# A change to a kernel

A Trainium2 kernel in Tile. Each change is traced through the code before it is run; then its result is given, and at the end why.

## The inputs

From the reference program:

~~~python
D_MODEL = 1024
BATCH = 1
SEQ = 1024
DEPTH = 1
D_MIX = D_MODEL
D_SSM = D_MIX // 2
SSM_GROUP = 16
N_SSM_GROUPS = D_SSM // SSM_GROUP
SSM_STATE = 64
N_DIR = 2
D_FOURIER = D_MIX - D_SSM
N_FOURIER_HEADS = 4
FOURIER_HEAD_DIM = D_FOURIER // N_FOURIER_HEADS
D_FF = 2816
CONV_WIDTH = 3
RMS_EPS = 1e-6
DT_MIN = 1e-3
DT_MAX = 1e-1
kernel_name = "hymba_style_s5_fnet_convffn_encoder"
_drawn_inputs = setup_inputs
def setup_inputs(seed: int = 0) -> dict:
    key = jax.random.key(seed)
    ks = jax.random.split(key, 24)
    f32 = jnp.float32
    G, P, H = N_SSM_GROUPS, SSM_STATE, SSM_GROUP
    def nrm(k, shape, scale):
        return jax.random.normal(k, shape, f32) * scale
    x = jax.random.normal(ks[0], (BATCH, SEQ, D_MODEL), f32)
    g_mix = 1.0 + nrm(ks[1], (DEPTH, D_MODEL), 0.02)
    w_in = nrm(ks[2], (DEPTH, D_MODEL, D_MIX), D_MODEL ** -0.5)
    ssm_lam_re = -0.5 * jnp.exp(nrm(ks[3], (DEPTH, N_DIR, G, P), 0.05))
    n_idx = jnp.arange(P, dtype=f32)
    ssm_lam_im = math.pi * n_idx + nrm(ks[4], (DEPTH, N_DIR, G, P), 0.01)
    ssm_log_dt = jax.random.uniform(ks[5], (DEPTH, N_DIR, G), f32,
                                    math.log(DT_MIN), math.log(DT_MAX))
    b_scale = (2.0 * H) ** -0.5
    ssm_b_re = nrm(ks[6], (DEPTH, N_DIR, G, P, H), b_scale)
    ssm_b_im = nrm(ks[7], (DEPTH, N_DIR, G, P, H), b_scale)
    c_scale = P ** -0.5
    ssm_c_re = nrm(ks[8], (DEPTH, N_DIR, G, H, P), c_scale)
    ssm_c_im = nrm(ks[9], (DEPTH, N_DIR, G, H, P), c_scale)
    ssm_d = nrm(ks[10], (DEPTH, D_SSM), 1.0)
    w_glu = nrm(ks[11], (DEPTH, D_SSM, D_SSM), D_SSM ** -0.5)
    b_glu = nrm(ks[12], (DEPTH, D_SSM), 0.02)
    w_fourier = nrm(ks[13], (DEPTH, N_FOURIER_HEADS, FOURIER_HEAD_DIM, FOURIER_HEAD_DIM),
                    FOURIER_HEAD_DIM ** -0.5)
    w_out = nrm(ks[14], (DEPTH, D_MIX, D_MODEL), D_MIX ** -0.5)
    g_ffn = 1.0 + nrm(ks[15], (DEPTH, D_MODEL), 0.02)
    w_up = nrm(ks[16], (DEPTH, D_MODEL, 2 * D_FF), D_MODEL ** -0.5)
    conv_w = nrm(ks[17], (DEPTH, CONV_WIDTH, 2 * D_FF), CONV_WIDTH ** -0.5)
    conv_b = nrm(ks[18], (DEPTH, 2 * D_FF), 0.02)
    w_down = nrm(ks[19], (DEPTH, D_FF, D_MODEL), D_FF ** -0.5)
    g_final = 1.0 + nrm(ks[20], (D_MODEL,), 0.02)
    return {
        "x": x, "g_mix": g_mix, "w_in": w_in,
        "ssm_lam_re": ssm_lam_re, "ssm_lam_im": ssm_lam_im, "ssm_log_dt": ssm_log_dt,
        "ssm_b_re": ssm_b_re, "ssm_b_im": ssm_b_im, "ssm_c_re": ssm_c_re, "ssm_c_im": ssm_c_im,
        "ssm_d": ssm_d, "w_glu": w_glu, "b_glu": b_glu, "w_fourier": w_fourier,
        "w_out": w_out, "g_ffn": g_ffn, "w_up": w_up, "conv_w": conv_w, "conv_b": conv_b,
        "w_down": w_down, "g_final": g_final,
    }
def setup_inputs(seed=0):
    import zlib
    import numpy as np
    out = dict(_drawn_inputs(seed))
    spreads = {}
    factors = {'g_mix': 4.707,
     'ssm_lam_re': 8.0,
     'b_glu': 8.0,
     'g_ffn': 4.033,
     'conv_b': 4.046,
     'g_final': 2.95}
    for name, (base, spread) in spreads.items():
        noise = np.random.default_rng([zlib.crc32(name.encode()), seed]).standard_normal(out[name].shape)
        drawn = base * np.exp(spread * noise) if base else spread * noise
        out[name] = __import__('jax').numpy.asarray(drawn.astype(out[name].dtype))
    for name, factor in factors.items():
        out[name] = (out[name] * factor).astype(out[name].dtype)
    return out
~~~

## The kernel

This version passes the check below.

~~~python
import math
from contextlib import ExitStack
import numpy as np
import concourse.bass as bass
import concourse.tile as tile
from concourse import mybir
from concourse.masks import make_identity
from concourse._compat import with_exitstack
F32 = mybir.dt.float32
F32R = mybir.dt.float32r
I32 = mybir.dt.int32
BF16 = mybir.dt.bfloat16
AF = mybir.ActivationFunctionType
ALU = mybir.AluOpType
PSUM = bass.MemoryType.PSUM
DRAM = bass.MemoryType.DRAM
P = 128
L = 1024
D = 1024
NS = 8
NCH = 128
D_FF = 2816
NFF = D_FF // P
G = 32
EPS = 1e-6
MAGIC = 12582912.0
LA = 3
NBM = 4
NTM = 2
NWP = 5
NSPLIT = 9
NTAB = 1026
NT4 = 9
def bc(ap, axis, n):
    ap = ap.unsqueeze(axis)
    shape = list(ap.shape)
    shape[axis] = n
    return ap.broadcast_to(shape)
@with_exitstack
def encoder_block(
    ctx: ExitStack,
    tc: tile.TileContext,
    x, g_mix, w_in, lam_re, lam_im, log_dt, b_re, b_im, c_re, c_im,
    d_skip, w_glu, b_glu, w_four, w_out, g_ffn, w_up, conv_w, conv_b,
    w_down, g_final, hdft, dtab, alt, dmask, out,
    dbg=None,
):
    nc = tc.nc
    V, A, PE, GP = nc.vector, nc.scalar, nc.tensor, nc.gpsimd
    ps = ctx.enter_context(tc.tile_pool(name="ps", bufs=4, space=PSUM))
    dram = ctx.enter_context(tc.tile_pool(name="dram", bufs=1, space=DRAM))
    const = ctx.enter_context(tc.tile_pool(name="const", bufs=1))
    outer = ctx.enter_context(tc.tile_pool(name="outer", bufs=1))
    chain = {}
    last_mm = [None]
    def bank(name):
        return ps.tile([P, 512], F32, name=name, tag="bank_a")
    def bank2(name):
        return ps.tile([P, 512], F32, name=name, tag="bank_b")
    def after(ins, prev):
        tc.add_manual_dep(
            ins.ins, prev.ins.name,
            mybir.DependencyInfo(mybir.DependencyClass.NoSync, mybir.DependencyReason.DATA),
            reason="issue order",
        )
    def mm(o, lhsT, rhs, start, stop, key=None):
        i = PE.matmul(o, lhsT, rhs, start=start, stop=stop)
        last_mm[0] = i
        if key is not None:
            if key in chain:
                after(i, chain[key])
            chain[key] = i
        return i
    def t4(name, dt=F32, shape=(P, 1024)):
        return outer.tile(list(shape), dt, name=name, tag="t4", bufs=NT4)
    ident = const.tile([P, P], F32, name="ident")
    make_identity(nc, ident)
    def gbc(src, t, prev=None):
        i = nc.sync.dma_start(t, src.partition_broadcast(P))
        if prev is not None:
            after(i, prev)
        A.activation(t, t, AF.Copy, scale=-1.0 / 8192.0)
        return t
    def split(dst_hi, dst_lo, src):
        A.activation(dst_hi, src, AF.Copy)
        return V.tensor_sub(dst_lo, src, dst_hi.bitcast(F32))
    st_chain = []
    def st_load(i):
        if st_chain:
            after(i, st_chain[-1])
        st_chain.append(i)
    def load_split(src, a, name, w=None):
        st = outer.tile([P, 512], F32, name=name + "_st", tag="st", bufs=3)
        sv = st.rearrange("p (a b) -> p a b", a=a) if a > 1 else st
        st_load(nc.sync.dma_start(sv, src))
        if w is None:
            w = outer.tile([P, 2, 512], F32R, name=name, tag="wp", bufs=NWP)
        split(w[:, 0], w[:, 1], st)
        return w.rearrange("p t (a b) -> p t a b", a=a) if a > 1 else w
    def load_cols(src, c0, name):
        v = src[:, c0:c0 + P].rearrange("(k p) c -> p k c", p=P)
        return [load_split(v[:, 4 * i:4 * i + 4], 4, f"{name}_{i}") for i in range(2)]
    def rstd_of(ss, name):
        v = const.tile([P, 1], F32, name=name + "_v", tag="rs_v", bufs=2)
        V.tensor_scalar(v, ss, 1.0 / D, EPS, ALU.mult, ALU.add)
        y = const.tile([P, 1], F32, name=name + "_y", tag="rs_y", bufs=2)
        t = const.tile([P, 1], F32, name=name + "_t", tag="rs_t", bufs=2)
        V.tensor_scalar(y.bitcast(I32), v.bitcast(I32), -0.5, float(0x5F3759DF), ALU.mult, ALU.add)
        for c in (-3.0, -12.0, -768.0):
            V.scalar_tensor_tensor(t, y, v, y, ALU.mult, ALU.mult)
            V.scalar_tensor_tensor(y, t, c, y, ALU.add, ALU.mult)
        return y
    def normed(src, gb, name, alloc):
        ss = const.tile([P, 1], F32, name=name + "_ss", tag="ss", bufs=2)
        hg = alloc(name + "_hg")
        xs = alloc(name + "_xs")
        GP.tensor_mul(hg, src, gb)
        A.activation(xs, src, AF.Square, accum_out=ss)
        r = rstd_of(ss, name)
        return hg, xs, r
    def norm_transpose(src, gb, s, xh, xl, name, alloc):
        hg, xs, r = normed(src, gb, name, alloc)
        V.tensor_scalar(xs, hg, r, None, ALU.mult)
        return transposed(xs, s, xh, xl, name)
    def transposed(xs, s, xh, xl, name):
        for hf in range(2):
            pt = bank2(f"{name}_pt{hf}")
            for k in range(4):
                PE.transpose(pt[:, k * P:(k + 1) * P], xs[:, (4 * hf + k) * P:(4 * hf + k + 1) * P], ident)
            pv = pt.rearrange("p (k t) -> p k t", k=4)
            oh = xh[:, 4 * hf:4 * hf + 4, s * P:(s + 1) * P]
            ol = xl[:, 4 * hf:4 * hf + 4, s * P:(s + 1) * P]
            A.activation(oh, pv, AF.Copy)
            last = V.tensor_sub(ol, pv, oh.bitcast(F32))
        return last
    def proj(w, xh, xl, name, ns=(0, 1)):
        pp = {n: bank(f"{name}_{n}") for n in ns}
        for k in range(8):
            for wi, xx in ((0, xh), (0, xl), (1, xh)):
                for n in ns:
                    mm(pp[n], w[k // 4][:, wi, k % 4], xx[:, k, n * 512:(n + 1) * 512],
                       start=(k == 0 and wi == 0 and xx is xh), stop=(k == 7 and wi == 1))
        return pp
    xv = x[0].rearrange("(c s) d -> s c d", s=NS)
    ov = out.rearrange("o (c s) d -> (o s) c d", s=NS)
    s5 = tc.tile_pool(name="s5", bufs=1)
    sp = s5.__enter__()
    def q(name, shape=(P, G), dt=F32, tag="q", bufs=13):
        return sp.tile(list(shape), dt, name=name, tag=tag, bufs=bufs)
    def keep(name, shape=(P, G), dt=F32):
        return sp.tile(list(shape), dt, name=name)
    NG = 2
    NB = G // NG
    W = 130
    xh = outer.tile([P, 8, L], F32R, name="xh", tag="x32", bufs=2)
    xl = outer.tile([P, 8, L], F32R, name="xl", tag="x32", bufs=2)
    xrs = [t4(f"xr{s}") for s in range(NS)]
    nc.sync.dma_start(xrs[0], xv[0])
    gm = gbc(g_mix[0], t4("gm"))
    def norm1(s):
        xr = xrs[s]
        ss = const.tile([P, 1], F32, name=f"n1_{s}_ss", tag="ss", bufs=2)
        junk = q(f"n1_{s}_sq", (P, D), BF16, tag="t3", bufs=1)
        A.activation(junk, xr, AF.Square, accum_out=ss)
        r = rstd_of(ss, f"n1_{s}")
        if s == 0:
            V.scalar_tensor_tensor(xr, xr, r, gm, ALU.mult, ALU.mult)
        else:
            GP.tensor_mul(xr, xr, gm)
            A.activation(xr[:, 0:512], xr[:, 0:512], AF.Copy, scale=r)
            V.tensor_scalar(xr[:, 512:1024], xr[:, 512:1024], r, None, ALU.mult)
        transposed(xr, s, xh, xl, f"n1_{s}")
    for s in range(1, 4):
        nc.sync.dma_start(xrs[s], xv[s])
    for s in range(4):
        norm1(s)
    win = {}
    def load_win(ct):
        win[ct] = load_cols(w_in[0], ct * P, f"win{ct}")
    load_win(0)
    for s in range(4, NS):
        nc.sync.dma_start(xrs[s], xv[s])
    load_win(1)
    prow = outer.tile([G, 512], F32, name="prow", tag="st", bufs=3)[:, 0:384].rearrange("g (a n) -> g a n", a=3)
    nc.sync.dma_start(prow[:, 0].rearrange("g (d p) -> g d p", d=2), lam_re[0].rearrange("d g p -> g d p"))
    nc.sync.dma_start(prow[:, 1].rearrange("g (d p) -> g d p", d=2), lam_im[0].rearrange("d g p -> g d p"))
    ldt = sp.tile([G, 2], F32, name="ldt")
    nc.sync.dma_start(ldt, log_dt[0].rearrange("d g -> g d"))
    rawb = keep("rawb", (P, NB, 2, NG, 16))
    rawc = keep("rawc", (P, NB, 2, NG, 16))
    for i, src in enumerate((b_re, b_im)):
        rt = outer.tile([P, 512], F32, name=f"rawb{i}_st", tag="st", bufs=3)
        for d in range(2):
            nc.sync.dma_start(rt[d * 64:(d + 1) * 64].rearrange("p (g h) -> p g h", g=G),
                              src[0, d].rearrange("g p h -> p g h"))
        A.activation(rawb[:, :, i].rearrange("p b g h -> p b (g h)"), rt.rearrange("p (b n) -> p b n", b=NB), AF.Copy)
    for s in range(4, NS):
        norm1(s)
    V.tensor_copy(prow[:, 2].rearrange("g (d p) -> g d p", d=2), bc(ldt, 2, 64))
    pp = bank2("pp")
    for i in range(3):
        PE.transpose(pp[:, i * G:(i + 1) * G], prow[:, i], ident[:G, :G])
    prm = keep("prm", (P, 3, G))
    V.tensor_copy(prm.rearrange("p a g -> p (a g)"), pp[:, :3 * G])
    lre, lim = prm[:, 0], prm[:, 1]
    for i, src in enumerate((c_re, c_im)):
        rt = outer.tile([P, 512], F32, name=f"rawc{i}_st", tag="st", bufs=3)
        rv = rt.rearrange("p (c d n) -> p c d n", c=4, d=2)
        for d in range(2):
            nc.sync.dma_start(rv[:, :, d], src[0, d].rearrange("(c g) h n -> (g h) c n", c=4))
        pb = bank2(f"praw{i}")
        for c in range(4):
            PE.transpose(pb[:, c * P:(c + 1) * P], rv[:, c].rearrange("p d n -> p (d n)"), ident)
        A.activation(rawc[:, :, i].rearrange("p b g h -> p b (g h)"), pb.rearrange("p (b n) -> p b n", b=NB),
                     AF.Copy, scale=(-1.0 if i else 1.0))
    def exp_acc(z, name):
        zc = q(name + "_zc")
        V.tensor_scalar(zc, z, -104.0, 100.0, ALU.max, ALU.min)
        n = q(name + "_n")
        V.tensor_scalar(n, zc, 1.4426950408889634, MAGIC, ALU.mult, ALU.add)
        V.tensor_scalar(n, n, MAGIC, None, ALU.subtract)
        r = q(name + "_r")
        V.scalar_tensor_tensor(r, n, -0.693145751953125, zc, ALU.mult, ALU.add)
        V.scalar_tensor_tensor(r, n, -1.42860682030941723212e-6, r, ALU.mult, ALU.add)
        p = q(name + "_p")
        V.tensor_scalar(p, r, 1.0 / 5040.0, None, ALU.mult)
        for k in (6, 5, 4, 3, 2, 1):
            V.scalar_tensor_tensor(p, p, 1.0 / math.factorial(k), r, ALU.add, ALU.mult)
        V.tensor_scalar(n, n, -127.0, 128.0, ALU.max, ALU.min)
        e = q(name + "_e", dt=I32)
        V.tensor_scalar(e, n, 127.0, 8388608.0, ALU.add, ALU.mult)
        V.scalar_tensor_tensor(p, p, 1.0, e.bitcast(F32), ALU.add, ALU.mult)
        return p
    dt = exp_acc(prm[:, 2], "dt")
    av = q("av")
    V.tensor_mul(av, lre, dt)
    th = q("th")
    V.tensor_mul(th, lim, dt)
    er = exp_acc(av, "er")
    kk = q("kk")
    V.tensor_scalar(kk, th, 1.0 / math.pi, MAGIC, ALU.mult, ALU.add)
    V.tensor_scalar(kk, kk, MAGIC, None, ALU.subtract)
    rr = q("rr")
    V.scalar_tensor_tensor(rr, kk, -3.140625, th, ALU.mult, ALU.add)
    V.scalar_tensor_tensor(rr, kk, -9.67502593994140625e-4, rr, ALU.mult, ALU.add)
    V.scalar_tensor_tensor(rr, kk, -1.509957990978376432e-7, rr, ALU.mult, ALU.add)
    hk = q("hk")
    V.tensor_scalar(hk, kk, 0.5, None, ALU.mult)
    hr = q("hr")
    V.tensor_scalar(hr, hk, MAGIC, None, ALU.add)
    V.tensor_scalar(hr, hr, MAGIC, None, ALU.subtract)
    V.tensor_sub(hk, hk, hr)
    V.tensor_mul(hk, hk, hk)
    sg = q("sg")
    V.tensor_scalar(sg, hk, -8.0, 1.0, ALU.mult, ALU.add)
    zz = q("zz")
    V.tensor_mul(zz, rr, rr)
    sn = q("sn")
    V.tensor_scalar(sn, zz, 1.0 / math.factorial(13), None, ALU.mult)
    for k in (11, 9, 7, 5, 3):
        c = (1.0 if k % 4 == 1 else -1.0) / math.factorial(k)
        V.scalar_tensor_tensor(sn, sn, c, zz, ALU.add, ALU.mult)
    V.scalar_tensor_tensor(sn, sn, 1.0, rr, ALU.add, ALU.mult)
    V.tensor_mul(sn, sn, sg)
    cs = q("cs")
    V.tensor_scalar(cs, zz, -1.0 / math.factorial(14), None, ALU.mult)
    for k in (12, 10, 8, 6, 4, 2):
        c = (1.0 if k % 4 == 0 else -1.0) / math.factorial(k)
        V.scalar_tensor_tensor(cs, cs, c, zz, ALU.add, ALU.mult)
    V.scalar_tensor_tensor(cs, cs, 1.0, sg, ALU.add, ALU.mult)
    pw = t4("pw", shape=(P, 4, 8, G))
    pwr, pwi, ta, tb = (pw[:, i] for i in range(4))
    V.tensor_mul(pwr[:, 0], er, cs)
    V.tensor_mul(pwi[:, 0], er, sn)
    def cmul(eng, outr, outi, ar, ai, br_, bi_, ta, tb):
        eng.tensor_mul(ta, ar, br_)
        eng.tensor_mul(tb, ai, bi_)
        eng.tensor_sub(outr, ta, tb)
        eng.tensor_mul(ta, ar, bi_)
        eng.tensor_mul(tb, ai, br_)
        eng.tensor_add(outi, ta, tb)
    for n in (1, 2, 4):
        cmul(V, pwr[:, n:2 * n], pwi[:, n:2 * n], pwr[:, 0:n], pwi[:, 0:n],
             bc(pwr[:, n - 1], 1, n), bc(pwi[:, n - 1], 1, n), ta[:, :n], tb[:, :n])
    den = q("den")
    V.tensor_mul(den, lre, lre)
    d2 = q("d2")
    V.tensor_mul(d2, lim, lim)
    V.tensor_add(den, den, d2)
    rec = q("rec")
    V.reciprocal(rec, den)
    V.tensor_mul(d2, den, rec)
    V.tensor_scalar(d2, d2, -1.0, 2.0, ALU.mult, ALU.add)
    V.tensor_mul(rec, rec, d2)
    qr = q("qr")
    V.tensor_mul(qr, lre, rec)
    qi = q("qi")
    V.scalar_tensor_tensor(qi, lim, -1.0, rec, ALU.mult, ALU.mult)
    lm1 = q("lm1")
    V.tensor_scalar(lm1, pwr[:, 0], -1.0, None, ALU.add)
    fr = q("fr")
    fi = q("fi")
    cmul(V, fr, fi, lm1, pwi[:, 0], qr, qi, ta[:, 0], tb[:, 0])
    r8 = keep("r8")
    V.tensor_mul(r8, er, er)
    V.tensor_mul(r8, r8, r8)
    V.tensor_mul(r8, r8, r8)
    ec, es = cs, sn
    for j in range(3):
        e2, s2 = q(f"e2_{j}"), q(f"s2_{j}")
        cmul(V, e2, s2, ec, es, ec, es, ta[:, 0], tb[:, 0])
        ec, es = e2, s2
    V.tensor_mul(ta[:, 0], ec, ec)
    V.tensor_mul(tb[:, 0], es, es)
    V.tensor_add(ta[:, 0], ta[:, 0], tb[:, 0])
    V.tensor_scalar(ta[:, 0], ta[:, 0], -0.5, 1.5, ALU.mult, ALU.add)
    V.tensor_mul(ec, ec, ta[:, 0])
    V.tensor_mul(es, es, ta[:, 0])
    ecn = q("ecn")
    V.tensor_scalar(ecn, es, -1.0, None, ALU.mult)
    gst = keep("gst", (P, 8, NB, 3, NG))
    pst = keep("pst", (P, 8, NB, 3, NG))
    w1t = keep("w1t", (P, NB, 2, NG, 16))
    w2t = keep("w2t", (P, NB, 3, NG, 8))
    def part(a, i):
        return a[:, :, :, i]
    def grp(a):
        return a.rearrange("p s (b g) -> p s b g", g=NG)
    def place(dst, src, fwd):
        for i in range(2):
            for half, r in ((slice(0, 64), fwd), (slice(64, 128), not fwd)):
                A.activation(part(dst, i)[half], grp(src[i][half, ::-1] if r else src[i][half]), AF.Copy)
    gt = t4("gt", shape=(P, 4, 8, G))
    gr_, gi_ = gt[:, 0], gt[:, 1]
    for o, f in ((gr_, fr), (gi_, fi)):
        V.tensor_copy(o[:, 0], f)
    cmul(V, gr_[:, 1:8], gi_[:, 1:8], pwr[:, 0:7], pwi[:, 0:7], bc(fr, 1, 7), bc(fi, 1, 7), gt[:, 2, 0:7], gt[:, 3, 0:7])
    place(gst, (gr_, gi_), True)
    pt_ = t4("pt", shape=(P, 4, 8, G))
    cmul(V, pt_[:, 0], pt_[:, 1], pwr, pwi, bc(ec, 1, 8), bc(ecn, 1, 8), pt_[:, 2], pt_[:, 3])
    place(pst, (pt_[:, 0], pt_[:, 1]), False)
    A.activation(part(gst, 2), part(gst, 0), AF.Copy)
    A.activation(part(pst, 2), part(pst, 0), AF.Copy)
    V.tensor_scalar(es[64:128], es[64:128], -1.0, None, ALU.mult)
    def pair(a):
        return a.rearrange("p (b g) -> p b g", g=NG)
    cur = (ec, es)
    for wt_, lv in ((w1t, 4), (w2t, 3)):
        wr, wi = wt_[:, :, 0], wt_[:, :, 1]
        GP.memset(wr[:, :, :, 0], 1.0)
        GP.memset(wi[:, :, :, 0], 0.0)
        for j in range(lv):
            n = 1 << j
            tw = q(f"tw{lv}_{j}", (P, 2, NB, NG, 8), tag="t3", bufs=1)
            cmul(GP, wr[:, :, :, n:2 * n], wi[:, :, :, n:2 * n], wr[:, :, :, :n], wi[:, :, :, :n],
                 bc(pair(cur[0]), 3, n), bc(pair(cur[1]), 3, n), tw[:, 0, :, :, :n], tw[:, 1, :, :, :n])
            nx = (q(f"wc_{lv}_{j}"), q(f"ws_{lv}_{j}"))
            cmul(V, nx[0], nx[1], cur[0], cur[1], cur[0], cur[1], ta[:, 1], tb[:, 1])
            cur = nx
    GP.tensor_copy(w2t[:, :, 2], w2t[:, :, 0])
    dmk = keep("dmk", (P, 16))
    nc.sync.dma_start(dmk[96:128], dmask)
    scd = keep("scd", (P, 2, NG, W))
    scr = keep("scr", (P, NG, W))
    cbr = keep("cbr", (P, 8, 2, 16))
    cbi = keep("cbi", (P, 8, 2, 16))
    for t in (scd, scr, cbr, cbi):
        GP.memset(t, 0.0)
    def w_in_tile(ct, ns=(0, 1)):
        if ct not in win:
            load_win(ct)
        return proj(win[ct], xh, xl, f"pin{ct}", ns)
    udr = dram.tile([512, NS, NCH], F32, name="udr")
    vts = [None] * 4
    uts = {}
    def w_in_u(ct, ns=(0, 1)):
        pa = w_in_tile(ct, ns)
        if ct not in uts:
            uts[ct] = t4(f"ut{ct}")
        for n in ns:
            A.activation(uts[ct][:, n * 512:(n + 1) * 512], pa[n], AF.Copy)
        if 1 in ns:
            nc.sync.dma_start(udr[ct * P:(ct + 1) * P].rearrange("a s c -> a (s c)"), uts[ct])
    def w_in_v(h):
        pa = w_in_tile(4 + h)
        vts[h] = t4(f"vt{h}")
        for n in range(2):
            A.activation(vts[h][:, n * 512:(n + 1) * 512], pa[n], AF.Copy)
    class Batch:
        pass
    bs = [Batch() for _ in range(NB)]
    cts = [Batch() for _ in range(4)]
    def load_u(ct):
        u = sp.tile([P, 8, NCH], F32, name=f"u{ct}", tag="u", bufs=2)
        for s in range(NS):
            nc.sync.dma_start(
                u[s * 16:(s + 1) * 16],
                udr[ct * P:(ct + 1) * P, s].rearrange("(g h) c -> h g c", h=16),
            )
        cts[ct].u = u
    def t2(name):
        return q(name, (P, 2 * NG * P), tag="t2", bufs=2)
    def prep_ct(ct):
        for dst, i in ((cbr, 0), (cbi, 1)):
            for d in range(2):
                hs = slice(64 * d, 64 * d + 64)
                GP.tensor_copy(
                    dst[hs, :, d].rearrange("p (b g) h -> p b g h", g=NG),
                    rawc[hs, 4 * ct:4 * ct + 4, i])
        cts[ct].kf = q(f"kf{ct}", (P, 8, 16), tag="kf", bufs=1)
        cts[ct].kb = q(f"kb{ct}", (P, 8, 16), tag="kb", bufs=1)
    def slots(a, b, swap=0):
        return bc(a[:, :, b, swap:swap + 2].rearrange("p s i g -> p (i g) s"), 3, 16)
    def heads(a, b):
        return bc(a[:, b].rearrange("p i g h -> p (i g) h"), 2, 8)
    def prep(b):
        c, ct, sb = bs[b], b // 4, b % 4
        if sb == 0:
            prep_ct(ct)
        bt = q(f"bt{b}", (P, 2, NG, 8, 16), tag="bt", bufs=1)
        for i, op in ((0, ALU.subtract), (1, ALU.add)):
            m = t2(f"b{b}_{i}").rearrange("p (n s h) -> p n s h", n=2 * NG, s=8)
            V.tensor_mul(m, slots(gst, b, i), heads(rawb, b))
            V.tensor_tensor(bt[:, i], m[:, 0:NG], m[:, NG:2 * NG], op)
        c.bm = q(f"bm{b}", (P, 2, NG, P), tag="bm", bufs=NBM)
        pt = bank2(f"pbm{b}")
        btv = bt.rearrange("p i g s h -> p (i g) (s h)")
        for n in range(2 * NG):
            PE.transpose(pt[:, n * P:(n + 1) * P], btv[:, n], ident)
        A.activation(c.bm.rearrange("p i g n -> p (i g n)"), pt, AF.Copy)
        pk = bank2(f"pk{b}")
        for g in range(NG):
            for i, cc in ((0, cbr), (1, cbi)):
                mm(pk[:, g * 32:(g + 1) * 32], btv[:, i * NG + g],
                   cc[:, NG * sb + g].rearrange("p d h -> p (d h)"), start=(i == 0), stop=(i == 1), key=f"pk{b}")
        pkv = pk[:, :NG * 32].rearrange("p (g d h) -> p g d h", g=NG, d=2)
        A.activation(cts[ct].kf[:, NG * sb:NG * sb + NG], pkv[:, :, 0], AF.Copy)
        A.activation(cts[ct].kb[:, NG * sb:NG * sb + NG], pkv[:, :, 1], AF.Copy)
        if sb == 3:
            toeplitz(ct)
    def toeplitz(ct):
        kf, kb = cts[ct].kf, cts[ct].kb
        dd = q(f"dd{ct}", (P, 8, 16), tag="dd", bufs=1)
        GP.memset(dd[96:128], 0.0)
        nc.sync.dma_start(dd[112:128], kb[0:16])
        ds_ = q(f"ds{ct}", (P, 8, 16), tag="ds", bufs=1)
        nc.sync.dma_start(ds_[96:128].rearrange("p g h -> p (g h)"), d_skip[0, ct * P:(ct + 1) * P].partition_broadcast(32))
        V.tensor_mul(ds_[96:128], ds_[96:128], bc(dmk[96:128], 1, 8))
        V.tensor_add(dd[96:128], dd[96:128], ds_[96:128])
        V.tensor_add(kf[96:128], kf[96:128], dd[96:128])
        kd = dram.tile([240, P], F32, name=f"kd{ct}")
        nc.sync.dma_start(kd[P:240], kb[16:P].rearrange("p g h -> p (g h)"))
        nc.sync.dma_start(kd[0:P], kf.rearrange("p g h -> p (g h)"))
        tm = q(f"tm{ct}", (P, 8, 8, 16), tag="tm", bufs=NTM)
        nc.sync.dma_start(tm[:, ::-1].rearrange("p t g h -> p t (g h)"),
                          bass.AP(kd.tensor, kd.offset, [[P, P], [16 * P, 8], [1, P]]))
        cts[ct].tm = tm
    def tables(b):
        c = bs[b]
        c.wt = q(f"wt{b}", (P, 2, NG, 8, 16), tag="wt", bufs=2)
        for i, op in ((0, ALU.subtract), (1, ALU.add)):
            m = q(f"w{b}_{i}", (P, 2 * NG, 8, 16), tag="t3", bufs=1)
            GP.tensor_mul(m, bc(w1t[:, b].rearrange("p i g n -> p (i g) n"), 2, 8),
                          bc(w2t[:, b, i:i + 2].rearrange("p i g n -> p (i g) n"), 3, 16))
            GP.tensor_tensor(c.wt[:, i], m[:, 0:NG], m[:, NG:2 * NG], op)
        c.cm = q(f"cm{b}", (P, 2, NG, 8, 16), tag="cm", bufs=2)
        for i in range(2):
            m = q(f"c{b}_{i}", (P, 2 * NG, 8, 16), tag="t3", bufs=1)
            GP.tensor_mul(m, slots(pst, b, i), heads(rawc, b))
            if i == 0:
                GP.tensor_add(c.cm[:, 0], m[:, 0:NG], m[:, NG:2 * NG])
            else:
                GP.tensor_sub(c.cm[:, 1], m[:, NG:2 * NG], m[:, 0:NG])
    def states(b):
        c, ct, sb = bs[b], b // 4, b % 4
        pst_ = bank2(f"ps{b}")
        for i in range(2):
            for g in range(NG):
                n = i * NG + g
                c.s_last = PE.matmul(pst_[:, n * P:(n + 1) * P], c.bm[:, i, g], cts[ct].u[:, NG * sb + g],
                                     start=True, stop=True)
        A.activation(scr[:, :, 1:129], bc(r8[:, NG * b:NG * b + NG], 2, NCH), AF.Copy)
        sv = pst_.rearrange("p (i g c) -> p i g c", i=2, g=NG)
        wv = c.wt.rearrange("p i g j n -> p i g (j n)")
        for i in range(2):
            m = t2(f"r{b}_{i}").rearrange("p (i g c) -> p i g c", i=2, g=NG)
            V.tensor_mul(m, sv, wv if i == 0 else wv[:, ::-1])
            if i == 0:
                V.tensor_add(scd[:, 0, :, 1:129], m[:, 0], m[:, 1])
            else:
                V.tensor_sub(scd[:, 1, :, 1:129], m[:, 1], m[:, 0])
        n = 2 * NG * W
        so = q(f"so{b}", (P, 2 + n), tag="so", bufs=1)
        m = NG * W
        rf = scr.rearrange("p g w -> p (g w)")
        for i in range(2):
            df = scd[:, i].rearrange("p g w -> p (g w)")
            V.tensor_tensor_scan(so[0:64, 2 + i * m:2 + i * m + m], rf[0:64], df[0:64], 0.0, ALU.mult, ALU.add)
            V.tensor_tensor_scan(so[64:128, i * m:i * m + m][:, ::-1], rf[64:128, ::-1], df[64:128, ::-1], 0.0,
                                 ALU.mult, ALU.add)
        xs = so[:, 2:2 + n].rearrange("p (i g w) -> p i g w", i=2, g=NG)[:, :, :, :NCH]
        c.yy = q(f"yy{b}", (P, 2, NG, NCH), tag="yy", bufs=2)
        for i, op in ((0, ALU.subtract), (1, ALU.add)):
            m = t2(f"x{b}_{i}").rearrange("p (i g c) -> p i g c", i=2, g=NG)
            V.tensor_mul(m, xs, wv if i == 0 else wv[:, ::-1])
            V.tensor_tensor(c.yy[:, i], m[:, 0], m[:, 1], op)
    def outputs(b):
        c, ct, sb = bs[b], b // 4, b % 4
        if sb == 0:
            cts[ct].ys = q(f"ys{ct}", (P, 8, 8, 16), tag="ys", bufs=1)
        ys = cts[ct].ys
        py = bank2(f"py{b}")
        for g in range(NG):
            o = py[:, g * P:(g + 1) * P]
            m = mm(o, cts[ct].u[:, NG * sb + g], cts[ct].tm[:, :, NG * sb + g], start=True, stop=False, key=f"py{b}")
            if g == 0 and b + 1 < NB and hasattr(bs[b + 1], "s_last"):
                after(m, bs[b + 1].s_last)
            for i in range(2):
                mm(o, c.yy[:, i, g], c.cm[:, i, g].rearrange("p t h -> p (t h)"),
                   start=False, stop=(i == 1), key=f"py{b}")
        A.activation(ys[:, :, NG * sb:NG * sb + NG].rearrange("p t g h -> p g t h"),
                     py[:, :NG * P].rearrange("p (g t h) -> p g t h", g=NG, t=8), AF.Copy)
        if sb == 3:
            gelu_out(ct)
    def gelu_out(ct):
        z = t4(f"z{ct}")
        for hf in range(2):
            pt = bank2(f"pyt{ct}_{hf}")
            for t in range(4):
                PE.transpose(pt[:, t * P:(t + 1) * P], cts[ct].ys[:, 4 * hf + t].rearrange("p g h -> p (g h)"), ident)
            A.activation(z[:, hf * 512:(hf + 1) * 512], pt, AF.Gelu_apprx_tanh)
        cts[ct].z = z
    def s5_step(b):
        if b + LA < NB:
            prep(b + LA)
        if b + 1 < NB:
            tables(b + 1)
        states(b)
        if b > 0:
            outputs(b - 1)
        if b in (4, 8):
            load_u(1 + b // 4)
    for n in range(2):
        for ct in range(2):
            w_in_u(ct, (n,))
    load_u(0)
    load_u(1)
    for b in range(LA):
        prep(b)
    tables(0)
    w_in_u(2)
    w_in_u(3)
    s5_step(0)
    for h in range(4):
        w_in_v(h)
        s5_step(h + 1)
    fw = outer.tile([P, 8192], F32R, name="fw", tag="x32", bufs=2)
    yf = outer.tile([P, 4, 2, L], F32R, name="yf", tag="x32", bufs=2)
    NT = 2 * 2 * NTAB
    tab = fw[:, 0:NT].rearrange("p (t a n) -> p t a n", t=2, a=2)
    pq = fw[:, NT:NT + 2048].rearrange("p (t q a d) -> p t q a d", t=2, q=4, a=2)
    p256 = fw[0:1, NT + 2048:NT + 3072].rearrange("p (t h d) -> p t h d", t=2, h=4)
    altr = fw[0:1, NT + 3072:NT + 3072 + 258]
    for c in range(9):
        n = min(512, NT - 512 * c)
        ft = outer.tile([P, 512], F32, name=f"ft{c}", tag="st", bufs=3)
        i = nc.sync.dma_start(ft[:, :n], dtab[:, 512 * c:512 * c + n])
        if c == 0:
            after(i, last_mm[0])
        st_load(i)
        A.activation(fw[:, 512 * c:512 * c + n], ft[:, :n], AF.Copy)
    ft = outer.tile([P, 512], F32, name="ft9", tag="st", bufs=3)
    st_load(nc.sync.dma_start(ft[0:1, :258], alt))
    A.activation(altr, ft[0:1, :258], AF.Copy)
    hd = t4("hd", shape=(P, 2, 128))
    nc.sync.dma_start(hd, hdft)
    wf = t4("wf", shape=(P, 4, 128))
    nc.sync.dma_start(wf, w_four[0].rearrange("h c d -> c h d"))
    m12 = t4("m12", shape=(P, 2, 4, 128))
    for i in range(2):
        pm = bank(f"pm{i}")
        PE.matmul(pm, hd[:, i], wf.rearrange("p h d -> p (h d)"), start=True, stop=True)
        A.activation(m12[:, i].rearrange("p h d -> p (h d)"), pm, AF.Copy)
    a256 = const.tile([P, 4], F32, name="a256")
    def fourier_head(h):
        v = vts[h].rearrange("p (s c) -> p s c", s=NS)
        vv = t4(f"vv{h}", shape=(P, 2, 8, 64))
        ve, vo = vv[:, 0], vv[:, 1]
        for o, op in ((ve, ALU.add), (vo, ALU.subtract)):
            V.tensor_tensor(o[:, 1:8], v[:, 1:8, 0:64], v[:, 7:0:-1, 127:63:-1], op)
            V.tensor_tensor(o[:, 0, 1:64], v[:, 0, 1:64], v[:, 0, 127:64:-1], op)
        cb = t4(f"cb{h}", shape=(P, 4, 8, 32))
        for qq, (o, op) in enumerate(((ve, ALU.add), (ve, ALU.subtract), (vo, ALU.subtract), (vo, ALU.add))):
            V.tensor_tensor(cb[:, qq, 1:8], o[:, 1:8, 0:32], o[:, 7:0:-1, 63:31:-1], op)
            V.tensor_tensor(cb[:, qq, 0, 1:32], o[:, 0, 1:32], o[:, 0, 63:32:-1], op)
            if qq < 2:
                V.tensor_tensor(cb[:, qq, 0, 0:1], v[:, 0, 0:1], v[:, 0, 64:65], op)
        V.memset(cb[:, 2, 0, 0:1], 0.0)
        V.tensor_copy(cb[:, 3, 0, 0:1], vo[:, 0, 32:33])
        V.tensor_copy(a256[:, h:h + 1], ve[:, 0, 32:33])
        for half in range(2):
            pb = bank(f"pq{h}_{half}")
            pbv = pb.rearrange("p (q a d) -> p q a d", q=2, a=2)
            for q2 in range(2):
                for a in range(2):
                    PE.matmul(
                        pbv[:, q2, a],
                        cb[:, 2 * half + q2, 4 * a:4 * a + 4].rearrange("p s c -> p (s c)"),
                        m12[:, half, h], start=True, stop=True)
            split(pq[:, 0, 2 * half:2 * half + 2], pq[:, 1, 2 * half:2 * half + 2], pbv)
        pr = bank(f"p256_{h}")
        PE.matmul(pr[0:1, 0:128], a256[:, h:h + 1], m12[:, 0, h], start=True, stop=True)
        split(p256[:, 0, h], p256[:, 1, h], pr[0:1, 0:128])
        y = t4(f"yfs{h}", shape=(P, NS, NCH))
        for par in range(2):
            col = (0, 514)[par]
            ne = (258, 256)[par]
            pe_ = bank(f"pe{h}_{par}")
            po_ = bank(f"po{h}_{par}")
            qe, qo = (0, 2) if par == 0 else (1, 3)
            for dst, qq, c0, n in ((po_, qo, col + ne, 256), (pe_, qe, col, ne)):
                first = True
                for a in range(2):
                    for pi, ti in ((0, 0), (0, 1), (1, 0)):
                        last = a == 1 and pi == 1 and not (par == 0 and dst is pe_)
                        mm(dst[:, :n], pq[:, pi, qq, a], tab[:, ti, a, c0:c0 + n], start=first, stop=last)
                        first = False
                if par == 0 and dst is pe_:
                    mm(dst[:, :n], p256[:, 0, h], altr, start=False, stop=False)
                    mm(dst[:, :n], p256[:, 1, h], altr, start=False, stop=True)
            yl = y[:, par::2, 0:64]
            A.activation(yl, po_[:, :256].rearrange("p (s c) -> p s c", s=4), AF.Copy)
            ev = pe_[:, :256].rearrange("p (s c) -> p s c", s=4)
            if par == 0:
                V.tensor_add(y[:, 6:0:-2, 127:63:-1], ev[:, 1:4], yl[:, 1:4])
                V.tensor_add(y[:, 0, 127:64:-1], ev[:, 0, 1:64], yl[:, 0, 1:64])
                V.tensor_copy(y[:, 0, 64:65], pe_[:, 256:257])
            else:
                V.tensor_add(y[:, 7::-2, 127:63:-1], ev, yl)
            V.tensor_sub(yl, ev, yl)
        return split(yf[:, h, 0], yf[:, h, 1], y.rearrange("p s c -> p (s c)"))
    for h in range(4):
        fourier_head(h) if h < 3 else None
        s5_step(5 + h)
    four_end = fourier_head(3)
    zf = outer.tile([P, 4, 2, L], F32R, name="zf", tag="x32", bufs=2)
    def zsplit(ct):
        return split(zf[:, ct, 0], zf[:, ct, 1], cts[ct].z)
    pend_z = [ct for ct in range(4) if hasattr(cts[ct], "z")]
    for ct in pend_z:
        zsplit(ct)
    for b in range(9, NB):
        s5_step(b)
        for ct in range(3):
            if ct not in pend_z and hasattr(cts[ct], "z"):
                zsplit(ct)
                pend_z.append(ct)
    outputs(NB - 1)
    s5_end = zsplit(3)
    s5.__exit__(None, None, None)
    fp = ctx.enter_context(tc.tile_pool(name="fp", bufs=1))
    def pg4(name):
        return fp.tile([P, L], F32R, name=name, tag="pg", bufs=8)
    def wd_tile(name):
        return fp.tile([P, 2, 512], F32R, name=name, tag="wd", bufs=4)
    def cv_tile(name):
        return fp.tile([P, L], F32, name=name, tag="cv", bufs=4)
    crow = t4("crow", shape=(48, 4, P))
    for k in range(3):
        nc.sync.dma_start(crow[0:NFF * 2, k], conv_w[0, k].rearrange("(j p) -> j p", p=P))
    nc.sync.dma_start(crow[0:NFF * 2, 3], conv_b[0].rearrange("(j p) -> j p", p=P))
    brow = t4("brow", shape=(4, P))
    nc.sync.dma_start(brow, b_glu[0].rearrange("(j p) -> j p", p=P))
    pc = bank("pc")
    for k in range(4):
        PE.transpose(pc[:, k * 44:(k + 1) * 44], crow[0:44, k], ident[:44, :44])
    PE.transpose(pc[:, 176:180], brow, ident[:4, :4])
    cw = const.tile([P, 180], F32, name="cw")
    V.tensor_copy(cw, pc[:, :180])
    hs_, h_dma = [], []
    for s in range(NS):
        ht = t4(f"h{s}")
        h_dma.append(nc.sync.dma_start(ht, xv[s]))
        after(h_dma[s], four_end if s < 3 else s5_end)
        hs_.append(ht)
    gf = gbc(g_ffn[0], t4("gf"), s5_end)
    def w_out_bottom():
        for n in range(2):
            wo = [w_out_block(1, n, k) for k in range(4)]
            for s in range(NS):
                w_out_rows(yf_k, wo, s, n)
    def w_out_block(part, n, k, dst=None):
        r0 = part * 512 + k * P
        return load_split(w_out[0][r0:r0 + P, n * 512:(n + 1) * 512], 1, f"wo{part}_{n}_{k}", dst)
    def w_out_rows(yk, wo, s, n):
        po = bank(f"pwo_{n}_{s}")
        first = True
        for k in range(4):
            for yi, wi in ((0, 0), (0, 1), (1, 0)):
                i = mm(po, yk(k, yi)[:, s * P:(s + 1) * P], wo[k][:, wi], start=first,
                       stop=(k == 3 and yi == 1))
                if first:
                    after(i, h_dma[s])
                first = False
        hv = hs_[s][:, n * 512:(n + 1) * 512]
        V.tensor_add(hv, hv, po)
    def yf_k(k, i):
        return yf[:, k, i]
    def ys_k(k, i):
        return yss[k][i]
    w_out_bottom()
    wg = [load_split(w_glu[0][k * P:(k + 1) * P], 1, f"wg{k}") for k in range(4)]
    yss = []
    for m in range(4):
        ysm = [pg4(f"ysm{m}_0"), pg4(f"ysm{m}_1")]
        for n in range(2):
            pg = bank(f"pg{m}_{n}")
            ns_ = slice(n * 512, (n + 1) * 512)
            first = True
            for k in range(4):
                for wi, zi in ((0, 0), (0, 1), (1, 0)):
                    mm(pg, wg[k][:, wi, m * P:(m + 1) * P], zf[:, k, zi, ns_],
                       start=first, stop=(k == 3 and wi == 1))
                    first = False
            sgm = fp.tile([P, 512], F32, name=f"sgm{m}_{n}", tag="cv", bufs=4)
            A.activation(sgm, pg, AF.Sigmoid, bias=cw[:, 176 + m:177 + m])
            zs = fp.tile([P, 512], F32, name=f"zs{m}_{n}", tag="cv", bufs=4)
            V.tensor_add(zs, zf[:, m, 0, ns_].bitcast(F32), zf[:, m, 1, ns_].bitcast(F32))
            V.tensor_mul(sgm, sgm, zs)
            split(ysm[0][:, ns_], ysm[1][:, ns_], sgm)
        yss.append(ysm)
    wo = [[w_out_block(0, n, k, wd_tile(f"wot{n}_{k}") if n else None) for k in range(4)] for n in range(2)]
    x2h = outer.tile([P, 8, L], F32R, name="x2h", tag="x32", bufs=2)
    x2l = outer.tile([P, 8, L], F32R, name="x2l", tag="x32", bufs=2)
    for s in range(NS):
        for n in range(2):
            w_out_rows(ys_k, wo[n], s, n)
        n2_end = norm_transpose(hs_[s], gf, s, x2h, x2l, f"n2_{s}", cv_tile)
    GS = 2
    NGR = NFF // GS
    def conv(pp, ct, name):
        cv = cv_tile(name)
        a = [pp[i] for i in range(2)]
        w0, w1, w2, b = (cw[:, k * 44 + ct:k * 44 + ct + 1] for k in range(4))
        for i in range(2):
            A.activation(cv[:, i * 512:(i + 1) * 512], a[i], AF.Identity, bias=b, scale=w1)
        def tap(lo, hi, src, w):
            V.scalar_tensor_tensor(cv[:, lo:hi], src, w, cv[:, lo:hi], ALU.mult, ALU.add)
        tap(128, 640, a[0], w0)
        tap(0, 384, a[0][:, 128:512], w2)
        tap(896, 1023, a[0][:, 1:128], w2)
        tap(640, 1024, a[1][:, 0:384], w0)
        tap(1, 128, a[1][:, 384:511], w0)
        tap(384, 896, a[1], w2)
        return cv
    def up_pair(j):
        wg_ = load_cols(w_up[0], j * P, f"wug{j}")
        pg = proj(wg_, x2h, x2l, f"pug{j}")
        wv_ = load_cols(w_up[0], D_FF + j * P, f"wuv{j}")
        pv = proj(wv_, x2h, x2l, f"puv{j}")
        cg = conv(pg, j, f"cg{j}")
        cv = conv(pv, NFF + j, f"cv{j}")
        A.activation(cg, cg, AF.Gelu_apprx_tanh)
        V.tensor_mul(cg, cg, cv)
        at = [pg4(f"act{j}_0"), pg4(f"act{j}_1")]
        split(at[0], at[1], cg)
        wd = [load_split(w_down[0][j * P:(j + 1) * P, n * 512:(n + 1) * 512], 1, f"wd{j}_{n}", wd_tile(f"wd{j}_{n}"))
              for n in range(2)]
        return at, wd
    def down(acts, last):
        for s in range(NS):
            for n in range(2):
                pd = bank2(f"pd{s}_{n}")
                first = True
                for i, (at, wd) in enumerate(acts):
                    for ai, wi in ((0, 0), (0, 1), (1, 0)):
                        mm(pd, at[ai][:, s * P:(s + 1) * P], wd[n][:, wi],
                           start=first, stop=(i == len(acts) - 1 and ai == 1))
                        first = False
                hv = hs_[s][:, n * 512:(n + 1) * 512]
                V.tensor_add(hv, hv, pd)
            if last:
                o, sq, r = normed(hs_[s], gl, f"n3_{s}", cv_tile)
                A.activation(o, o, AF.Copy, scale=r)
                nc.sync.dma_start(ov[s], o)
    gl = gbc(g_final, t4("gl"), n2_end)
    pend = None
    for gr in range(NGR):
        cur_ = [up_pair(gr * GS)]
        if pend is not None:
            down(pend, False)
        for i in range(1, GS):
            cur_.append(up_pair(gr * GS + i))
        pend = cur_
    down(pend, True)
_INS = ['x', 'g_mix', 'w_in', 'ssm_lam_re', 'ssm_lam_im', 'ssm_log_dt', 'ssm_b_re', 'ssm_b_im', 'ssm_c_re',
        'ssm_c_im', 'ssm_d', 'w_glu', 'b_glu', 'w_fourier', 'w_out', 'g_ffn', 'w_up', 'conv_w', 'conv_b',
        'w_down', 'g_final']
_OUTS = [((1, 1024, 1024), 'float32')]
def _round12(a):
    b = np.ascontiguousarray(a, np.float32).view(np.uint32).astype(np.uint64)
    b = (b + 0x7FF + ((b >> 12) & 1)) & 0xFFFFF000
    return b.astype(np.uint32).view(np.float32)
def _constants():
    i = np.arange(128)
    ang = 2.0 * np.pi * (np.outer(i, i) % 128) / 128.0
    sc = 1.0 / math.sqrt(1024.0 * 128.0)
    hdft = np.stack([np.cos(ang) * sc, np.sin(ang) * sc], axis=1).astype(np.float32)
    s, c = np.meshgrid(np.arange(8), np.arange(32), indexing="ij")
    l = (8 * c + s).reshape(2, 128)
    kc = np.arange(64)
    ke = np.concatenate([8 * kc + s_ for s_ in (0, 2, 4, 6)])
    ko = np.concatenate([8 * kc + s_ for s_ in (1, 3, 5, 7)])
    def ang_of(l_, k_):
        return 2.0 * np.pi * ((l_[..., None] * k_) % 1024) / 1024.0
    kee = np.concatenate([ke, [512, 512]])
    ls = np.where(l == 0, 256, l)
    full = np.concatenate([np.cos(ang_of(l, kee)), np.sin(ang_of(l, ke)),
                           np.cos(ang_of(l, ko)), np.sin(ang_of(ls, ko))], axis=-1)
    full = full.transpose(1, 0, 2)
    hi = _round12(full.astype(np.float32))
    lo = _round12((full - hi).astype(np.float32))
    dtab = np.ascontiguousarray(np.stack([hi, lo], axis=1), np.float32).reshape(128, -1)
    alt = np.where((kee // 2) % 2 == 0, 1.0, -1.0).astype(np.float32)[None]
    dmask = np.concatenate([np.zeros((16, 16)), np.eye(16)]).astype(np.float32)
    return {"hdft": hdft, "dtab": dtab, "alt": alt, "dmask": dmask}
def kernel(**inputs):
    import numpy as _np
    import concourse.bacc as _bacc
    import concourse.tile as _tile
    from concourse import mybir as _mybir
    from concourse.bass_utils import run_bass_kernel_spmd as _run
    nc = _bacc.Bacc("TRN2", target_bir_lowering=False, num_devices=1)
    arrays, args = {}, []
    feeds = [(n, _np.ascontiguousarray(inputs[n])) for n in _INS] + list(_constants().items())
    for name, a in feeds:
        arrays[f"in_{name}_dram"] = a
        args.append(nc.dram_tensor(f"in_{name}_dram", a.shape, _mybir.dt.from_np(a.dtype), kind="ExternalInput").ap())
    for i, (shape, dtype) in enumerate(_OUTS):
        dt = _mybir.dt.from_np(_np.dtype(dtype))
        args.append(nc.dram_tensor(f"out_{i}_dram", shape, dt, kind="ExternalOutput").ap())
    with _tile.TileContext(nc, schedule_with_timeline_sim=True) as tc:
        encoder_block(tc, *args)
    r = _run(nc, [arrays], core_ids=[0])
    return r.results[0]["out_0_dram"]
~~~

## The check

Each version is built for the chip and then run in the instruction-level simulator with its race detector on. The run must end, and the outputs must be finite and agree with the reference within bounds. A version can fail by a data race, a semaphore race, a deadlock, NaN or inf, wrong values, a read of memory that it has not written, or a refusal by the build. The simulator fills memory that was never written with NaN and refuses most reads of bytes that still belong to an earlier tile. Tile gives a tile its slot at its first write; tiles of one tag take their slots in the order in which the code first writes them, while other ready work may be reordered; a deadlock over slots is found when the kernel is built.

## Change 1, to the kernel above

~~~diff
--- before.py
+++ after.py
@@ -157,6 +157,13 @@
     xrs = [t4(f"xr{s}") for s in range(NS)]
     nc.sync.dma_start(xrs[0], xv[0])
     gm = gbc(g_mix[0], t4("gm"))
+    prow = outer.tile([G, 512], F32, name="prow", tag="st", bufs=3)[:, 0:384].rearrange("g (a n) -> g a n", a=3)
+    nc.sync.dma_start(prow[:, 0].rearrange("g (d p) -> g d p", d=2), lam_re[0].rearrange("d g p -> g d p"))
+    nc.sync.dma_start(prow[:, 1].rearrange("g (d p) -> g d p", d=2), lam_im[0].rearrange("d g p -> g d p"))
+    ldt = sp.tile([G, 2], F32, name="ldt")
+    nc.sync.dma_start(ldt, log_dt[0].rearrange("d g -> g d"))
+    for s in range(1, 4):
+        nc.sync.dma_start(xrs[s], xv[s])
     def norm1(s):
         xr = xrs[s]
         ss = const.tile([P, 1], F32, name=f"n1_{s}_ss", tag="ss", bufs=2)
@@ -170,32 +177,17 @@
             A.activation(xr[:, 0:512], xr[:, 0:512], AF.Copy, scale=r)
             V.tensor_scalar(xr[:, 512:1024], xr[:, 512:1024], r, None, ALU.mult)
         transposed(xr, s, xh, xl, f"n1_{s}")
-    for s in range(1, 4):
-        nc.sync.dma_start(xrs[s], xv[s])
-    for s in range(4):
+    for s in range(2):
         norm1(s)
     win = {}
     def load_win(ct):
         win[ct] = load_cols(w_in[0], ct * P, f"win{ct}")
-    load_win(0)
-    for s in range(4, NS):
-        nc.sync.dma_start(xrs[s], xv[s])
-    load_win(1)
-    prow = outer.tile([G, 512], F32, name="prow", tag="st", bufs=3)[:, 0:384].rearrange("g (a n) -> g a n", a=3)
-    nc.sync.dma_start(prow[:, 0].rearrange("g (d p) -> g d p", d=2), lam_re[0].rearrange("d g p -> g d p"))
-    nc.sync.dma_start(prow[:, 1].rearrange("g (d p) -> g d p", d=2), lam_im[0].rearrange("d g p -> g d p"))
-    ldt = sp.tile([G, 2], F32, name="ldt")
-    nc.sync.dma_start(ldt, log_dt[0].rearrange("d g -> g d"))
-    rawb = keep("rawb", (P, NB, 2, NG, 16))
-    rawc = keep("rawc", (P, NB, 2, NG, 16))
-    for i, src in enumerate((b_re, b_im)):
-        rt = outer.tile([P, 512], F32, name=f"rawb{i}_st", tag="st", bufs=3)
-        for d in range(2):
-            nc.sync.dma_start(rt[d * 64:(d + 1) * 64].rearrange("p (g h) -> p g h", g=G),
-                              src[0, d].rearrange("g p h -> p g h"))
-        A.activation(rawb[:, :, i].rearrange("p b g h -> p b (g h)"), rt.rearrange("p (b n) -> p b n", b=NB), AF.Copy)
-    for s in range(4, NS):
-        norm1(s)
+    def w_in_load():
+        load_win(0)
+        for s in range(4, NS):
+            nc.sync.dma_start(xrs[s], xv[s])
+        load_win(1)
+    w_in_load()
     V.tensor_copy(prow[:, 2].rearrange("g (d p) -> g d p", d=2), bc(ldt, 2, 64))
     pp = bank2("pp")
     for i in range(3):
@@ -203,16 +195,6 @@
     prm = keep("prm", (P, 3, G))
     V.tensor_copy(prm.rearrange("p a g -> p (a g)"), pp[:, :3 * G])
     lre, lim = prm[:, 0], prm[:, 1]
-    for i, src in enumerate((c_re, c_im)):
-        rt = outer.tile([P, 512], F32, name=f"rawc{i}_st", tag="st", bufs=3)
-        rv = rt.rearrange("p (c d n) -> p c d n", c=4, d=2)
-        for d in range(2):
-            nc.sync.dma_start(rv[:, :, d], src[0, d].rearrange("(c g) h n -> (g h) c n", c=4))
-        pb = bank2(f"praw{i}")
-        for c in range(4):
-            PE.transpose(pb[:, c * P:(c + 1) * P], rv[:, c].rearrange("p d n -> p (d n)"), ident)
-        A.activation(rawc[:, :, i].rearrange("p b g h -> p b (g h)"), pb.rearrange("p (b n) -> p b n", b=NB),
-                     AF.Copy, scale=(-1.0 if i else 1.0))
     def exp_acc(z, name):
         zc = q(name + "_zc")
         V.tensor_scalar(zc, z, -104.0, 100.0, ALU.max, ALU.min)
@@ -366,6 +348,26 @@
     cbi = keep("cbi", (P, 8, 2, 16))
     for t in (scd, scr, cbr, cbi):
         GP.memset(t, 0.0)
+    for s in range(2, NS):
+        norm1(s)
+    rawb = keep("rawb", (P, NB, 2, NG, 16))
+    rawc = keep("rawc", (P, NB, 2, NG, 16))
+    for i, src in enumerate((b_re, b_im)):
+        rt = outer.tile([P, 512], F32, name=f"rawb{i}_st", tag="st", bufs=3)
+        for d in range(2):
+            nc.sync.dma_start(rt[d * 64:(d + 1) * 64].rearrange("p (g h) -> p g h", g=G),
+                              src[0, d].rearrange("g p h -> p g h"))
+        A.activation(rawb[:, :, i].rearrange("p b g h -> p b (g h)"), rt.rearrange("p (b n) -> p b n", b=NB), AF.Copy)
+    for i, src in enumerate((c_re, c_im)):
+        rt = outer.tile([P, 512], F32, name=f"rawc{i}_st", tag="st", bufs=3)
+        rv = rt.rearrange("p (c d n) -> p c d n", c=4, d=2)
+        for d in range(2):
+            nc.sync.dma_start(rv[:, :, d], src[0, d].rearrange("(c g) h n -> (g h) c n", c=4))
+        pb = bank2(f"praw{i}")
+        for c in range(4):
+            PE.transpose(pb[:, c * P:(c + 1) * P], rv[:, c].rearrange("p d n -> p (d n)"), ident)
+        A.activation(rawc[:, :, i].rearrange("p b g h -> p b (g h)"), pb.rearrange("p (b n) -> p b n", b=NB),
+                     AF.Copy, scale=(-1.0 if i else 1.0))
     def w_in_tile(ct, ns=(0, 1)):
         if ct not in win:
             load_win(ct)
~~~

### Trace

1. The diff, hunk by hunk.
   - Hunk 1: `prow` (tag "st", bufs=3), its two DMAs, `ldt` with its DMA, and the loads of `xrs[1..3]` now stand before `def norm1`.
   - Hunk 2: `for s in range(4): norm1(s)` becomes `range(2)`. `load_win(0)`, the loads of `xrs[4..7]` and `load_win(1)` go into `w_in_load()`, called at once. The old `prow`/`ldt` lines, `rawb`/`rawc` with the `b_re`/`b_im` loads, and `norm1(4..7)` leave this place.
   - Hunk 3: the `c_re`/`c_im` loads with banks `praw0` and `praw1` (tag "bank_b", bufs=4) leave.
   - Hunk 4: after the memsets of `scd, scr, cbr, cbi` come `norm1(2..7)`, then the `rawb` and `rawc` blocks, unchanged in text.

2. Tag "t4", NT4 = 9. First writes in code order: xr0, gm, xr1, xr2, xr3, xr4, xr5, xr6, xr7. That is 9 tiles for 9 slots, so none waits. The next are pw, gt, pt, and only then ut0. Before, all eight `norm1` calls stood in front of pw; now only `norm1(0)` and `norm1(1)` do. Can pw, gt and pt find slots without `norm1(2)`?
   - pw: the last access of xr0 is the transposes of `norm1(0)`, which need only xr0, gm, `ident` and a bank. pw takes that slot.
   - gt: xr1 is finished after the transposes of `norm1(1)`. gt takes that slot.
   - pt: pw is still live, since `cmul(V, nx[0], nx[1], ..., ta[:, 1], tb[:, 1])` comes later and `ta`, `tb` are `pw[:, 2]`, `pw[:, 3]`. gm lives until `norm1(7)`, and xr2..xr7 are unread. What remains is gt. Its last readers are the activations of `place(gst, (gr_, gi_), True)`, which stands before the first write of pt. The later `A.activation(part(gst, 2), part(gst, 0), AF.Copy)` reads gst, not gt. So gt's slot goes to pt.
   The demand peaks at 9: xr2..xr7, gm, pw and one of gt or pt. There is no cycle, though no slot is spare.

3. After pt, ut0 needs a slot. `norm1(2)` needs no new t4 tile, as it works in place on xr2, and it frees xr2 when done. pt frees too after `place(pst, ...)`. Every later t4 tile stands after all eight norms, as before.

4. Tag "t3", bufs=1. The order was n1_0_sq .. n1_7_sq, then tw4_0 .. tw3_2. It is now n1_0_sq, n1_1_sq, tw4_0..tw4_3, tw3_0..tw3_2, n1_2_sq..n1_7_sq, then w0_0. Does some tw wait on a norm behind it?
   - tw4_0 waits only for n1_1_sq, written by one Square and read by nobody.
   - tw4_1 waits for the GP `cmul` with tw4_0, whose inputs are w1t and `cur`, made on Vector from ec and es. None reads xh or a later xr.
   - n1_2_sq waits for the last tw3_2 access, which needs nothing from `norm1(2)`.
   Sizes: `(P, 1024)` BF16 is 2048 bytes and `(P, 2, 16, 2, 8)` F32 is 512 elements, also 2048 bytes. The slot size is unchanged.

5. In-order queues could close a cycle that tags do not. On GP, the multiply of `norm1(2)` comes after Square has read xr2, because it overwrites xr2, and Square waits for tw3_2. If a scheduler placed that multiply before tw3_2's work, the queue would block. Its data dependence on Square, and Square's on the slot release, put it after tw3_2. On Vector, `rstd_of` for s = 2 depends on `accum_out=ss` from the same Square, so it too comes after. The parameter chain on Vector needs only prm, q tiles, r8 and pw/gt/pt. No edge points backwards.

6. Tag "st", bufs=3. The order is prow, win0_0, win0_1, win1_0, win1_1, rawb0, rawb1, rawc0, rawc1, win2_0 and on. prow now lives from the start until the three transposes into `pp`. Does win1_0 hang on it?
   - If it takes the slot of win0_0, that is free after `split(w[:, 0], w[:, 1], st)`.
   - If it must take prow's slot, it waits for the transposes, which need `V.tensor_copy(prow[:, 2]...)`, ldt, `ident` and one bank. None needs win1.
   The `st_chain` edges run win0_0, win0_1, win1_0, win1_1, win2_0; prow and the raw tiles are outside it, as before. The xr4..xr7 loads have slots of their own and stand between the two win loads, so pw's turn does not depend on win1. Tag "wp" sees the same five first tiles.

7. Tag "bank_b", 4 slots. Its order is n1_0 pt0/pt1, n1_1 pt0/pt1, pp, n1_2 pt0 .. n1_7 pt1, praw0, praw1, pbm0. pp takes the first evacuated bank, from `A.activation(oh, ...)` and `V.tensor_sub(ol, ...)` of `norm1(0)`. n1_2 and the rest follow, and pp is read once into prm. Each bank is fully written before its read: 4 transposes of 128 columns, or 96 columns for pp with `pp[:, :3 * G]` read. These transposes do not accumulate.

8. Who writes before the first read?
   - `prow[:, 0]` and `prow[:, 1]` by DMA, `prow[:, 2]` by the copy from ldt; transposes follow in code.
   - rawb, rawc: first readers are `prep_ct`, `prep` and `tables`, first called at `for b in range(LA): prep(b)`, after hunk 4. Nothing between the old place and the new reads them; the w1t and w2t loops use `cur` only.
   - xh and xl columns: `w_in_u(0, (0,))` reads columns 0..511, written by `norm1(0..3)`; n = 1 reads those of 4..7. All eight calls precede it in the code, so the tracked dependences cover them.
   - xr2, xr3: loaded in hunk 1, read only by `norm1(2)` and `norm1(3)`.

9. Names. `norm1` closes over xrs, gm, xh, xl and q. Between its definition and the late calls the code binds th, kk, rr, sn, cs, pw, ta, tb, den, rec, ec, es, cur, wt_, t, n and j; none of the closed-over names is rebound. `dt` is rebound, but `q` has its own parameter. `load_win` finds `win` defined.

10. "ss", "rs_v", "rs_y" and "rs_t" (bufs=2) are used in the same order s = 0..7. The "q" tag with 13 slots sees no tile added or moved. Pools hold the same tags, shapes and bufs, so space is unchanged. Every moved operand keeps its engine, with GP touching only SBUF. The gain branch `if s == 0` still applies to xr0 alone, so the arithmetic is the same.

11. Weighing: the riskiest new access is the first write of pt, with all nine t4 slots otherwise held by xr2..xr7, gm, pw and gt. It is closed by `place(gst, (gr_, gi_), True)`, the last reader of gt, standing before it. The t3 interleaving also runs forward only. No fault was found in ordering, values or space, and the forecast is that the version passes.

Verdict before the run: it passes the check (chance of passing: 93 in 100).

### Result

The version passed the check.

## Why change 1 passed

A near version deadlocked:

~~~text
DeadlockException: Deadlock detected!
Tile dd1_1604 (needed by I-1605, InstMemset from kernel.py::446) is waiting for a slot of tag 'dd' of pool 's5' (bufs=1); all of that tag's slots are held by dd0_1072.
Tile ds1_1607 (needed by I-1608, InstDMACopy from kernel.py::449) is waiting for a slot of tag 'ds' of pool 's5' (bufs=1); all of that tag's slots are held by ds0_1075.
Tile pw_207 (needed by I-209, InstTensorTensor from kernel.py::256) is waiting for a slot of tag 't4' of pool 'outer' (bufs=9); all of that tag's slots are held by gm_85, xr0_76, xr1_77, xr2_78, xr3_79, xr4_80, xr5_81, xr6_82, xr7_83.
[cut]
~~~

From that version to this one:

~~~diff
--- before.py
+++ after.py
@@ -178,5 +178,5 @@
             V.tensor_scalar(xr[:, 512:1024], xr[:, 512:1024], r, None, ALU.mult)
         transposed(xr, s, xh, xl, f"n1_{s}")
-    for s in range(0):
+    for s in range(2):
         norm1(s)
     win = {}
@@ -349,5 +349,5 @@
     for t in (scd, scr, cbr, cbi):
         GP.memset(t, 0.0)
-    for s in range(0, NS):
+    for s in range(2, NS):
         norm1(s)
     rawb = keep("rawb", (P, NB, 2, NG, 16))
~~~

The place most easily broken is tag "t4": nine slots, and xr0..xr7 with gm fill all nine. `pw` is first written before the late norms, so some xr must be finished by then. `for s in range(2): norm1(s)` does it: the transposes of `norm1(0)` and `norm1(1)` end xr0 and xr1, whose slots serve `pw` and `gt`; `pt` follows `gt`, last read by `place(gst, (gr_, gi_), True)`.

In the near version that loop was `range(0)`, and all eight norms stood after the parameter chain. The message shows `pw_207` waiting with exactly gm and xr0 to xr7 as holders.

Later code order alone would not forbid ready norms. The likely closing edge, whose waiter the cut message does not show, is tag "t3" with bufs=1: n1_0_sq is first written after the `tw` tiles. Those read `cur`, which comes from `ec` and `es`, normalised through `ta[:, 0]`, a part of `pw`. So `pw` needs xr0's slot, xr0 needs `norm1(0)`, and its Square needs the `tw` tiles, which need `pw`. The rule is first writes of one tag in code order, stated in the check. With two norms ahead, tw4_0 waits only for n1_1_sq, and n1_2_sq waits for work that already has `pw`.

On a chip. No chip run of this version is shown, and a pass in the simulator leaves that open.

The trace in hindsight. The forecast was right. Steps 2 and 4 decided it. Step 2 counted nine slots and gave xr0 to `pw` and xr1 to `gt`; recounted at `pt`, the other holders are six xr tiles, gm and `pw`, and `gt` does free the ninth. Step 4 showed that the "t3" order runs forward, and its 2048-byte sizes recount correctly. The pass settles for the build the doubts over the late norms and the early `prow`. No step rested on left-out lines.

To carry over. When a block that allocates from a full tag is moved ahead of work that frees that tag, count how many holders are finished before it, and check whether the freeing work needs a slot of another tag (here "t3", bufs=1) queued behind tiles that depend on the new allocation.
